# A change to a kernel

A Trainium2 kernel in Tile. Each change is traced through the code before it is run; then its result is given, and at the end why.

## The inputs

From the reference program:

~~~python
D_MODEL = 1024
BATCH = 1
SEQ = 256
DEPTH = 1
MLA_HEADS = 8
MLA_NOPE_DIM = 64
MLA_ROPE_DIM = 32
MLA_V_DIM = 64
MLA_Q_RANK = 256
MLA_KV_RANK = 128
MLA_WIDTH = MLA_HEADS * MLA_V_DIM
MOBA_HEADS = 8
MOBA_HEAD_DIM = 64
MOBA_WIDTH = MOBA_HEADS * MOBA_HEAD_DIM
MOBA_BLOCK = 256
MOBA_TOPK = 3
MOBA_Q_CHUNK = 16
ATTN_Q_BLOCK = 128
ROPE_THETA = 10000.0
EPS = 1e-6
N_BRANCHES = 2
IN_SIZES = (MLA_Q_RANK, MLA_KV_RANK, MLA_ROPE_DIM, MLA_WIDTH,
            MOBA_WIDTH, MOBA_WIDTH, MOBA_WIDTH, MOBA_WIDTH, N_BRANCHES * D_MODEL)
D_IN = MLA_Q_RANK + MLA_KV_RANK + MLA_ROPE_DIM + MLA_WIDTH + 4 * MOBA_WIDTH + N_BRANCHES * D_MODEL
kernel_name = "hybrid_mla_moba_gated_parallel"
_drawn_inputs = setup_inputs
def setup_inputs(seed: int = 0) -> dict:
    key = jax.random.key(seed)
    ks = jax.random.split(key, 20)
    def w(k, shape, fan_in, mult=1.0):
        return jax.random.normal(k, shape, jnp.float32) * (mult * fan_in ** -0.5)
    def gain(k, n):
        return 1.0 + 0.05 * jax.random.normal(k, (DEPTH, n), jnp.float32)
    x = jax.random.normal(ks[0], (BATCH, SEQ, D_MODEL), jnp.float32)
    c = jax.random.normal(ks[1], (BATCH, D_MODEL), jnp.float32)
    offset = jax.random.randint(ks[2], (BATCH, 1), 0, 1024, dtype=jnp.int32)
    positions = (offset + jnp.arange(SEQ, dtype=jnp.int32)[None, :]).astype(jnp.int32)
    return {
        "x": x,
        "c": c,
        "positions": positions,
        "w_ada": w(ks[3], (DEPTH, D_MODEL, 3 * D_MODEL), D_MODEL, 0.5),
        "b_ada": 0.01 * jax.random.normal(ks[4], (DEPTH, 3 * D_MODEL), jnp.float32),
        "g_pre": gain(ks[5], D_MODEL),
        "g_post": gain(ks[6], D_MODEL),
        "w_in": w(ks[7], (DEPTH, D_MODEL, D_IN), D_MODEL),
        "g_q_lat": gain(ks[8], MLA_Q_RANK),
        "w_uq": w(ks[9], (DEPTH, MLA_Q_RANK, MLA_HEADS * (MLA_NOPE_DIM + MLA_ROPE_DIM)), MLA_Q_RANK),
        "g_kv_lat": gain(ks[10], MLA_KV_RANK),
        "w_ukv": w(ks[11], (DEPTH, MLA_KV_RANK, MLA_HEADS * (MLA_NOPE_DIM + MLA_V_DIM)), MLA_KV_RANK),
        "w_o_mla": w(ks[12], (DEPTH, MLA_WIDTH, D_MODEL), MLA_WIDTH),
        "w_o_moba": w(ks[13], (DEPTH, MOBA_WIDTH, D_MODEL), MOBA_WIDTH),
        "b_merge": 0.01 * jax.random.normal(ks[14], (DEPTH, N_BRANCHES * D_MODEL), jnp.float32),
        "w_out": w(ks[15], (DEPTH, D_MODEL, D_MODEL), D_MODEL),
    }
def setup_inputs(seed=0):
    import zlib
    import numpy as np
    out = dict(_drawn_inputs(seed))
    spreads = {}
    factors = {'b_ada': 4.086, 'g_post': 3.644, 'g_q_lat': 8.0, 'g_kv_lat': 4.383, 'b_merge': 8.0}
    for name, (base, spread) in spreads.items():
        noise = np.random.default_rng([zlib.crc32(name.encode()), seed]).standard_normal(out[name].shape)
        drawn = base * np.exp(spread * noise) if base else spread * noise
        out[name] = __import__('jax').numpy.asarray(drawn.astype(out[name].dtype))
    for name, factor in factors.items():
        out[name] = (out[name] * factor).astype(out[name].dtype)
    return out
~~~

## The kernel

This version passes the check below. Lines that stand in the diff are not repeated here, as marked.

~~~python
from contextlib import ExitStack
import numpy as np
import concourse.bass as bass
import concourse.tile as tile
from concourse import mybir
from concourse._compat import with_exitstack
FT = mybir.dt.float32
FR = mybir.dt.float32r
I32 = mybir.dt.int32
AF = mybir.ActivationFunctionType
OP = mybir.AluOpType
AX = mybir.AxisListType
PSUM = bass.MemoryType.PSUM
P = 128
D = 1024
S = 256
H = 8
KT = D // P
EPS = 1e-6
# ... lines 20 to 27 stand in the diff
_TP = 2.0 * np.pi
_C1 = _cut(_TP, 12)
_C2 = _cut(_TP - _C1, 12)
_C3 = float(np.float32(_TP - _C1 - _C2))
@with_exitstack
def hybrid_layer_kernel(ctx: ExitStack, tc: tile.TileContext, x, cols, pos, cst, gpost, bgate,
                        wada, wadag, win1, win2, wuq, wukv, wo, wout, out):
    nc = tc.nc
    sb = ctx.enter_context(tc.tile_pool(name="sb", bufs=1))
# ... lines 37 to 78 stand in the diff
    G.memset(half_pi, float(np.float32(np.pi / 2)))
    mhalf = sb.tile([P, 4], FT, name="mhalf")
    G.memset(mhalf, -0.5)
    dummy = sb.tile([P, 1], FT, name="dummy")
# ... lines 83 to 112 stand in the diff
        for i in range(2):
            V.tensor_scalar(ac[i], r[:, i], sc[:, i:i + 1], None, op0=OP.mult)
# ... lines 115 to 137 stand in the diff
            held[0] += 1
# ... lines 139 to 165 stand in the diff
        V.tensor_scalar(xn[t], xs[:, t, :], rs[:, t:t + 1], None, op0=OP.mult)
        for g in range(2):
            b = bank(("tr", "sc")[g])
            for i in range(4):
                c0 = (4 * g + i) * P
                nc.tensor.transpose(b[:, i * P:(i + 1) * P], xn[t][:, c0:c0 + P], ident)
# ... lines 172 to 247 stand in the diff
        else:
            th = wk.tile([P, S], FT, name="th", bufs=2)
            act(th, o, AF.Tanh, scale=0.5)
# ... lines 251 to 268 stand in the diff
    vb = [vbt[:, t] for t in range(2)]
    va = [sb.tile([P, 512], FT, name=f"va{t}") for t in range(2)]
# ... lines 271 to 281 stand in the diff
            nc.tensor.transpose(b[:, i * P:(i + 1) * P], rr[w][:, t, i * P:(i + 1) * P], ident)
        act((qmT, kmT)[w][:, :, t * P:(t + 1) * P], b.rearrange("p (k n) -> p k n", k=4), AF.Copy)
    ssl = sb.tile([P, 4], FT, name="ssl")
    rsl = sb.tile([P, 4], FT, name="rsl")
    qlat = [sb.tile([P, 256], FT, name=f"qlat{t}") for t in range(2)]
    kvlat = [sb.tile([P, P], FT, name=f"kvlat{t}") for t in range(2)]
# ... lines 288 to 294 stand in the diff
    kl2 = sb.tile([P, S], FR, name="kl2")
    def lat_stats():
        sq = wk.tile([P, 512], FT, name="sq", tag="sq", bufs=1)
        for t in range(2):
            act(sq[:, :256], bA[t][:, 0:256], AF.Square, accum_out=ssl[:, 2 * t:2 * t + 1])
            act(sq[:, 256:384], bA[t][:, 256:384], AF.Square, accum_out=ssl[:, 2 * t + 1:2 * t + 2])
# ... lines 301 to 309 stand in the diff
        b = bank("tr")
        for t in range(2):
            for i in range(2):
                nc.tensor.transpose(b[:, i * S + t * P:i * S + (t + 1) * P], qlat[t][:, i * P:(i + 1) * P], ident)
        qlf = wk.tile([P, 2, S], FT, name="qlf", tag="sq", bufs=1)
        for i in range(2):
            act(qlf[:, i], b[:, i * S:(i + 1) * S], AF.Copy, scale=gq[:, i:i + 1])
        act(ql1, qlf, AF.Copy)
        V.tensor_tensor(ql2, qlf, ql1, op=OP.subtract)
        b = bank("tr")
        for t in range(2):
            nc.tensor.transpose(b[:, t * P:(t + 1) * P], kvlat[t], ident)
            nc.tensor.transpose(b[0:32, S + t * P:S + (t + 1) * P], kpe[:, t], ident)
        klf = wk.tile([P, S], FT, name="klf", tag="sq", bufs=1)
        act(klf, b[:, 0:S], AF.Copy, scale=gkv)
# ... lines 325 to 350 stand in the diff
            o = b[:, i * S:(i + 1) * S]
            for k in range(2):
# ... lines 353 to 358 stand in the diff
        for g in range(2):
            for t in range(2):
                nc.tensor.transpose(b[:, g * S + t * P:g * S + (t + 1) * P], qpe[:, t, g * P:(g + 1) * P], ident)
# ... lines 362 to 368 stand in the diff
            o = b[:, i * S:(i + 1) * S]
# ... lines 370 to 383 stand in the diff
    def scores(br, h):
        b = bank("sc")
        if br == "a":
            q, k, scale = qT[:, h], kT[:, h], 96.0 ** -0.5
        else:
            r0 = 64 * (h % 2)
# ... lines 390 to 396 stand in the diff
            a, e = (0, P) if t == 0 else (P, 3 * P)
            V.tensor_tensor_reduce(p[:, a:e], b[:, a:e], mask[:, (1 - t) * P:], scale=1.0, scalar=-3e38,
                                   op0=OP.add, op1=OP.max, accum_out=mx[:, t:t + 1])
        V.tensor_scalar(mx, mx, -scale, None, op0=OP.mult)
        for t in range(2):
            a, e = (0, P) if t == 0 else (P, 3 * P)
            act(p[:, a:e], p[:, a:e], AF.Exp, scale=scale, bias=mx[:, t:t + 1], accum_out=sm[:, t:t + 1])
        V.reciprocal(sm, sm)
        for t in range(2):
            a, e = (0, P) if t == 0 else (P, 3 * P)
            V.tensor_scalar(p[:, a:e], p[:, a:e], sm[:, t:t + 1], None, op0=OP.mult)
        pt[br, h] = p
    def p_tr(br, h):
        p = pt.pop((br, h))
        b = bank("tr")
        for i in range(3):
            nc.tensor.transpose(b[:, i * P:(i + 1) * P], p[:, i * P:(i + 1) * P], ident)
        pT = wk.tile([P, 384], FT, name="pT", bufs=4)
        act(pT, b[:, :384], AF.Copy)
        pTt[br, h] = pT
    def pv(br, m):
        v = va if br == "a" else vb
        b = bank("pv")
        for i in range(2):
            h = 2 * m + i
            mm(b[64 * i:64 * i + 64, 0:S], v[0][:, h * 64:h * 64 + 64], pTt[br, h][:, 0:S], start=True, stop=False,
               skip_group_check=True)
        for i in range(2):
            h = 2 * m + i
            mm(b[64 * i:64 * i + 64, P:S], v[1][:, h * 64:h * 64 + 64], pTt[br, h][:, S:384], start=False, stop=True,
               skip_group_check=True)
        if br not in u1:
            t1, t2 = ("qm", "km") if br == "a" else ("u1", "u2")
            u1[br] = sb.tile([P, 4, S], FR, name="u1" + br, tag=t1)
            u2[br] = sb.tile([P, 4, S], FR, name="u2" + br, tag=t2)
        u = wk.tile([P, S], FT, name="u", bufs=2)
        V.tensor_tensor(u, b[:, :S], sz[br, m], op=OP.mult)
        act(u1[br][:, m], u, AF.Copy)
        V.tensor_tensor(u2[br][:, m], u, u1[br][:, m], op=OP.subtract)
# ... lines 436 to 574 stand in the diff
    c = np.zeros((P, 416), np.float32)
    c[:, 0:32] = f
    c[:, 32:160] = np.eye(P, dtype=np.float32)
    i = np.arange(P)
    c[:, 288:416] = np.where(i[None, :] <= i[:, None], 0.0, -1e30)
    return c
def _layout(x, c, positions, w_ada, b_ada, g_pre, g_post, w_in, g_q_lat, w_uq, g_kv_lat, w_ukv,
            w_o_mla, w_o_moba, b_merge, w_out):
    A = np.ascontiguousarray
    def col(v):
        return v.reshape(-1, P).T
    def rows(w):
        return w.reshape(-1, P, w.shape[1])
    wa, wi = w_ada[0], w_in[0]
    cols = np.concatenate([col(c[0]), col(b_ada[0][:2 * D]), col(g_pre[0]), col(g_q_lat[0]),
                           col(g_kv_lat[0]), col(b_merge[0])], axis=1)
# ... lines 591 to 607 stand in the diff
             wukv=wukv, wo=wo, wout=wout)
    return {k: A(v) for k, v in d.items()}
def kernel(**inputs):
    import concourse.bacc as _bacc
    from concourse.bass_utils import run_bass_kernel_spmd as _run
    arrays = {f"in_{k}_dram": v for k, v in _layout(**{k: np.asarray(v) for k, v in inputs.items()}).items()}
    nc = _bacc.Bacc("TRN2", target_bir_lowering=False, num_devices=1)
# ... lines 615 to 621 stand in the diff
~~~

## The check

Each version is built for the chip and then run in the instruction-level simulator with its race detector on. The run must end, and the outputs must be finite and agree with the reference within bounds. A version can fail by a data race, a semaphore race, a deadlock, NaN or inf, wrong values, a read of memory that it has not written, or a refusal by the build. The simulator fills memory that was never written with NaN and refuses most reads of bytes that still belong to an earlier tile. Tile gives a tile its slot at its first write; tiles of one tag take their slots in the order in which the code first writes them, while other ready work may be reordered; a deadlock over slots is found when the kernel is built. The race detector takes semaphore waits and drains, with what follows from them, as order. Queue order serves between TensorE's matmuls and transposes, except in the row-tile case below; on another engine it does not order a compute instruction's write after an earlier compute instruction's read, whatever the distance. It also counts as data races, when nothing orders them, two engines on one PSUM bank and 32-partition quadrant, reads included; two matmuls from different row tiles of one tiling mode into one bank and quadrant; and two Pool instructions in which different Q7 cores both read or both write the same 16 partitions, the cores being counted from each operand's start partition. A wait on an engine's compute instruction covers its earlier compute instructions. Most reads of SBUF or PSUM bytes last written under another tensor's name are refused, padding included.

## Change 1, to the kernel above

~~~diff
--- before.py
+++ after.py
@@ -20,8 +20,8 @@
 N1 = 1952
 TWO_PI_HI = 6.28125 + 2.0 ** -9
 MAGIC = 1.5 * 2.0 ** 23
-ORDER = [("b", 0), ("b", 1), ("g", 0), ("b", 2), ("g", 1), ("b", 3), ("g", 2), ("g", 3), ("a", 0), ("g", 4), ("g", 5),
-         ("a", 1), ("g", 6), ("g", 7), ("a", 2), ("g", 8), ("g", 9), ("a", 3)] + [("g", i) for i in range(10, 16)]
+ORDER = ([("b", i) for i in range(4)] + [("g", 8 + i) for i in range(8)]
+         + [("a", 0), ("g", 0), ("a", 1), ("g", 1), ("a", 2), ("g", 2), ("a", 3)] + [("g", i) for i in range(3, 8)])
 def _cut(v, bits):
     m, e = np.frexp(v)
     return float(np.ldexp(np.floor(np.ldexp(m, bits)), int(e) - bits))
@@ -37,42 +37,34 @@
     rg = ctx.enter_context(tc.tile_pool(name="rg", bufs=3))
     wk = ctx.enter_context(tc.tile_pool(name="wk", bufs=2))
     ps = ctx.enter_context(tc.tile_pool(name="ps", bufs=2, space=PSUM))
-    ctx.enter_context(tc.manual_schedule())
     mm = nc.tensor.matmul
     act = nc.scalar.activation
     V = nc.vector
     G = nc.gpsimd
     def bank(tag):
         return ps.tile([P, 512], FT, name=tag)
-    xs = sb.tile([P, 2, D], FT, name="xs")
+    xs = sb.tile([P, 2, D], FT, name="xs", tag="xk")
     colt = sb.tile([P, 51], FT, name="colt")
     cstt = sb.tile([P, 416], FT, name="cstt")
     post = sb.tile([P, 2], I32, name="post")
     nc.sync.dma_start(colt, cols)
+    nc.sync.dma_start(post, pos)
+    nc.sync.dma_start(cstt, cst)
     for t in range(2):
         nc.sync.dma_start(xs[:, t, :], x[t * P:(t + 1) * P, :])
-    G.dma_start(post, pos)
-    G.dma_start(cstt, cst)
     invf = cstt[:, 0:32]
     ident = cstt[:, 32:160]
     mask = cstt[:, 160:416]
     c_col, bsh, bsc, gpre = colt[:, 0:8], colt[:, 8:24], colt[:, 16:24], colt[:, 24:32]
     gq, gkv, bm = colt[:, 32:34], colt[:, 34:35], colt[:, 35:51]
     raws, w1s, w2s = {}, {}, {}
-    RAW = 5
+    RAW, RING = 5, 5
     def raw(key, src, n=2048, parts=1):
         r = rg.tile([P, 2048], FT, name="raw", bufs=RAW)
-        st = n // parts
-        for i in range(parts):
-            nc.sync.dma_start(r[:, i * st:(i + 1) * st], src[:, i * st:(i + 1) * st])
+        cuts = [0, 1024, n] if parts == 2 else [0, n]
+        for c0, c1 in zip(cuts, cuts[1:]):
+            nc.sync.dma_start(r[:, c0:c1], src[:, c0:c1])
         raws[key] = r
-    def wtiles(key):
-        w1s[key] = rg.tile([P, 2048], FR, name="w1", bufs=2)
-        w2s[key] = rg.tile([P, 2048], FR, name="w2", bufs=2)
-    def split(key, a, b, eng=None):
-        r, w1, w2 = raws[key], w1s[key], w2s[key]
-        act(w1[:, a:b], r[:, a:b], AF.Copy)
-        (eng or V).tensor_tensor(w2[:, a:b], r[:, a:b], w1[:, a:b], op=OP.subtract)
     ones = sb.tile([P, P], FT, name="ones")
     G.memset(ones, 1.0)
     half_pi = sb.tile([P, 1], FT, name="half_pi")
@@ -83,30 +75,33 @@
     bmh = sb.tile([P, 16], FT, name="bmh")
     sc = sb.tile([P, 8], FT, name="sc")
     act(sc, c_col, AF.Tanh, scale=0.5)
+    act(dummy, half_pi, AF.Sin)
     V.scalar_tensor_tensor(sc, sc, 1.0, c_col, op0=OP.add, op1=OP.mult)
     V.tensor_scalar(sc, sc, 0.5, None, op0=OP.mult)
+    bg = sb.tile([P, 8], FT, name="bg")
+    V.scalar_tensor_tensor(bg, bsc, 1.0, gpre, op0=OP.add, op1=OP.mult)
+    V.tensor_scalar(bmh, bm, 0.5, None, op0=OP.mult)
     posf = sb.tile([P, 2], FT, name="posf")
     ang = sb.tile([P, 2, 32], FT, name="ang")
     kk = sb.tile([P, 2, 32], FT, name="kk")
     ssin = sb.tile([P, 2, 2, 32], FT, name="ssin")
     cos = sb.tile([P, 2, 32], FT, name="cos")
     def rope_angles():
-        V.tensor_copy(posf, post)
-        for t in range(2):
-            V.tensor_scalar(ang[:, t], invf, posf[:, t:t + 1], None, op0=OP.mult)
+        G.tensor_copy(posf, post)
+        for t in range(2):
+            G.tensor_scalar(ang[:, t], invf, posf[:, t:t + 1], None, op0=OP.mult)
         for step in (2.0 ** 24, 2.0 ** 12, 1.0):
-            V.tensor_scalar(kk, ang, float(1.0 / _TP), MAGIC * step, op0=OP.mult, op1=OP.add)
-            V.tensor_scalar(kk, kk, MAGIC * step, None, op0=OP.subtract)
+            G.tensor_scalar(kk, ang, float(1.0 / _TP), MAGIC * step, op0=OP.mult, op1=OP.add)
+            G.tensor_scalar(kk, kk, MAGIC * step, None, op0=OP.subtract)
             for cc in (_C1, _C2, _C3):
-                V.scalar_tensor_tensor(ang, kk, -cc, ang, op0=OP.mult, op1=OP.add)
+                G.scalar_tensor_tensor(ang, kk, -cc, ang, op0=OP.mult, op1=OP.add)
         fpi = 3.1415925
-        V.tensor_scalar(ang, ang, fpi, -fpi, op0=OP.min, op1=OP.max)
-        V.scalar_tensor_tensor(kk, ang, -1.0, ang, op0=OP.mult, op1=OP.max)
+        G.tensor_scalar(ang, ang, fpi, -fpi, op0=OP.min, op1=OP.max)
+        G.scalar_tensor_tensor(kk, ang, -1.0, ang, op0=OP.mult, op1=OP.max)
     def rope_tables():
         act(ssin[:, :, 0, :], ang, AF.Sin, scale=-1.0)
         act(ssin[:, :, 1, :], ang, AF.Sin)
         act(cos, kk, AF.Sin, scale=-1.0, bias=half_pi)
-        act(dummy, half_pi, AF.Tanh)
     def ada_dve(j):
         r = raws["ada", j].rearrange("p (k n) -> p k n", k=KT)
         ac = [wk.tile([P, 256], FT, name=f"acc{i}", tag=f"acc{i}", bufs=2) for i in range(2)]
@@ -115,23 +110,27 @@
         for k in range(2, KT):
             V.scalar_tensor_tensor(ac[k % 2], r[:, k], sc[:, k:k + 1], ac[k % 2], op0=OP.mult, op1=OP.add)
         release()
-        return ac
-    stream = ([(("f", 0), win2[0], 2048), (("uq", 0), wuq, 1536), (("ukv", 0), wukv, 1024)]
-              + [(("f", i), win2[i], 2048) for i in range(1, 12)]
-              + [(("o", i), wo[i], 2048) for i in range(4)]
-              + [(("out", i), wout[i], 2048) for i in range(4)])
-    loads = [(("ada", 0), wada[0], 2048)]
-    for j in range(KT):
-        loads.append((("w", j), win1[j], N1))
-        if j + 1 < KT:
-            loads.append((("ada", j + 1), wada[j + 1], 2048))
-    splits = []
-    for key, src, n in stream:
-        loads.append((key, src, n))
-        splits += [(key, a, min(a + 512, n)) for a in range(0, n, 512)]
+        V.tensor_tensor(ac[0], ac[0], ac[1], op=OP.add)
+        return ac[0]
+    stream = [(("w", j), win1[j], N1, 2) for j in range(KT)]
+    stream += [(("f", 0), win2[0], 2048, 1), (("f", 1), win2[1], 2048, 1), (("uq",), wuq, 1536, 1),
+               (("ukv",), wukv, 1024, 1)]
+    stream += [(("f", i), win2[i], 2048, 1) for i in range(2, 12)]
+    stream += [(("o" + "ba"[i // 2], i % 2), wo[i], 2048, 1) for i in range(4)]
+    stream += [(("out", i // 2, i % 2), wout[i], 2048, 1) for i in range(4)]
+    loads = [(("ada", 0), wada[0], 2048, 1)]
+    splits, order = [], []
+    for key, src, n, parts in stream:
+        if key[0] == "w" and key[1] + 1 < KT:
+            loads.append((("ada", key[1] + 1), wada[key[1] + 1], 2048, 1))
+        loads.append((key, src, n, parts))
+        for i, c0 in enumerate(range(0, n, 1024)):
+            m = min(1024, n - c0)
+            order.append(key + (i,))
+            splits += [(key + (i,), key, c0, a, min(a + 512, m), c0 + m == n) for a in range(0, m, 512)]
         if key[0] == "f" and key[1] >= 8:
-            loads.append((("g", key[1] - 8), wadag[key[1] - 8], 2048))
-    held = [0]
+            loads.append((("g", key[1] - 8), wadag[key[1] - 8], 2048, 1))
+    held, finished = [0], set()
     def pump():
         while loads and held[0] < RAW:
             raw(*loads.pop(0))
@@ -139,27 +138,46 @@
     def release():
         held[0] -= 1
         pump()
-    def split_some(n):
-        for _ in range(n):
-            if not splits:
-                return
-            k, a, b = splits.pop(0)
-            if a == 0:
-                wtiles(k)
-            split(k, a, b)
-            if not splits or splits[0][0] != k:
-                release()
-    def split_to(key):
-        while any(x[0] == key for x in splits):
-            split_some(1)
+    def split_one():
+        if not splits:
+            return False
+        u, key, c0, a, b, end = splits[0]
+        if a == 0:
+            i = order.index(u)
+            if i >= RING and order[i - RING] not in finished:
+                return False
+            w1s[u] = rg.tile([P, 1024], FR, name="w1", bufs=RING)
+            w2s[u] = rg.tile([P, 1024], FR, name="w2", bufs=RING)
+        splits.pop(0)
+        r = raws[key][:, c0 + a:c0 + b]
+        act(w1s[u][:, a:b], r, AF.Copy)
+        eng = G if key[0] == "w" and a else V
+        eng.tensor_tensor(w2s[u][:, a:b], r, w1s[u][:, a:b], op=OP.subtract)
+        if end and b == min(1024, b) and (not splits or splits[0][1] != key):
+            release()
+        return True
+    def split_ahead():
+        while split_one():
+            pass
+    def weights(u, k=None):
+        while any(x[0] == u for x in splits):
+            assert split_one(), u
+        w = w1s[u], w2s[u]
+        if k is None:
+            return w
+        return tuple(x.rearrange("p (k n) -> p k n", k=k) for x in w)
+    def done_with(*us):
+        finished.update(us)
+        split_ahead()
     pump()
     xnT = sb.tile([P, KT, S], FT, name="xnT", tag="big0")
     ss = sb.tile([P, 2], FT, name="ss")
     rs = sb.tile([P, 2], FT, name="rs")
-    scr = wk.tile([P, D], FT, name="scr", tag="scr", bufs=1)
+    scr = xnT.rearrange("p k n -> p (k n)")[:, 0:D]
     xn = {}
     for t in range(2):
         act(scr, xs[:, t, :], AF.Square, accum_out=ss[:, t:t + 1])
+    for t in range(2):
         V.tensor_scalar(rs[:, t:t + 1], ss[:, t:t + 1], 1.0 / D, EPS, op0=OP.mult, op1=OP.add)
         G.tensor_tensor(rs[:, t:t + 1], rs[:, t:t + 1], mhalf[:, 0:1], op=OP.pow)
         xn[t] = wk.tile([P, D], FT, name="xn", tag="xn", bufs=2)
@@ -172,76 +190,71 @@
             act(xnT[:, 4 * g:4 * g + 4, t * P:(t + 1) * P], b.rearrange("p (k n) -> p k n", k=4), AF.Copy)
     h1 = sb.tile([P, KT, S], FR, name="h1", tag="hy1")
     h2 = sb.tile([P, KT, S], FR, name="h2", tag="hy2")
+    rope_angles()
     acc0 = ada_dve(0)
     bQ = [bank("acc") for _ in range(2)]
     bK = [bank("sc") for _ in range(2)]
     bA = [bank("tr") for _ in range(2)]
     bV = [bank("pv") for _ in range(2)]
-    accs = [(bQ[0], 0, 416, 512), (bQ[1], 1, 416, 512), (bK[0], 0, 928, 512), (bK[1], 1, 928, 512),
-            (bA[0], 0, 0, 416), (bA[1], 1, 0, 416), (bV[0], 0, 1440, 512), (bV[1], 1, 1440, 512)]
+    accs = [(bQ[0], 0, 0, 512, 0), (bQ[1], 1, 0, 512, 0), (bK[0], 0, 512, 512, 0), (bK[1], 1, 512, 512, 0),
+            (bA[0], 0, 0, 416, 1), (bA[1], 1, 0, 416, 1), (bV[0], 0, 416, 512, 1), (bV[1], 1, 416, 512, 1)]
     def ada_cols(j, ac):
         c0 = 416 + 2 * j
         for i in range(2):
-            for k in range(2):
-                mm(bA[0][:, c0 + i:c0 + i + 1], ac[k][:, i * P:(i + 1) * P], ones[:, 0:1],
-                   start=(j == 0 and i == 0 and k == 0), stop=(k == 1), skip_group_check=True)
+            mm(bA[0][:, c0 + i:c0 + i + 1], ac[:, i * P:(i + 1) * P], ones[:, 0:1],
+               start=(j == 0 and i == 0), stop=True, skip_group_check=True)
         ab = wk.tile([P, 2], FT, name="ab", bufs=2)
         hf = wk.tile([P, S], FT, name="hf", tag="hf", bufs=2)
-        V.tensor_tensor(ab, bA[0][:, c0:c0 + 2], bsh[:, j:j + 9:8], op=OP.add)
-        V.tensor_scalar(ab[:, 1:2], ab[:, 1:2], 1.0, gpre[:, j:j + 1], op0=OP.add, op1=OP.mult)
+        act(ab[:, 0:1], bA[0][:, c0:c0 + 1], AF.Identity, bias=bsh[:, j:j + 1])
+        act(ab[:, 1:2], bA[0][:, c0 + 1:c0 + 2], AF.Identity, scale=gpre[:, j:j + 1], bias=bg[:, j:j + 1])
         act(hf, xnT[:, j], AF.Identity, scale=ab[:, 1:2], bias=ab[:, 0:1])
         act(h1[:, j], hf, AF.Copy)
-        V.tensor_tensor(h2[:, j], hf, h1[:, j], op=OP.subtract)
-    def split_in(j):
-        wtiles(("w", j))
-        for a, b, e in ((416, 928, V), (928, 1440, G), (0, 416, V), (1440, 1952, G)):
-            split(("w", j), a, b, e)
-        release()
+        (G if j else V).tensor_tensor(h2[:, j], hf, h1[:, j], op=OP.subtract)
     def proj(j, which, lst):
-        w1, w2 = w1s["w", j], w2s["w", j]
-        ha, wa = ((h1, w1), (h2, w1), (h1, w2))[which]
-        for b, t, o, n in lst:
+        for b, t, o, n, u in lst:
+            w1, w2 = weights(("w", j, u))
+            ha, wa = ((h1, w1), (h2, w1), (h1, w2))[which]
             mm(b[:, :n], ha[:, j, t * P:(t + 1) * P], wa[:, o:o + n],
                start=(j == 0 and which == 0 and b is not bA[0]),
                stop=(j == KT - 1 and which == 2), skip_group_check=True)
+    for i in range(8):
+        mm(bV[0][:, :P], ones, ones, start=True, stop=True)
     ada_cols(0, acc0)
-    split_in(0)
-    for j in range(KT):
-        if j + 1 < KT:
-            nacc = ada_dve(j + 1)
-            if j == 1:
-                rope_angles()
-            proj(j, 0, accs)
-            proj(j, 1, accs)
-            ada_cols(j + 1, nacc)
-            proj(j, 2, accs)
-            split_in(j + 1)
-            if j == 2:
-                rope_tables()
-        else:
-            split_some(4)
-            for a in accs:
-                for wh in range(3):
-                    proj(j, wh, [a])
+    for j in range(KT - 1):
+        if j == 0:
+            acc = ada_dve(1)
+            split_ahead()
+        if j == 3:
+            act(dummy, half_pi, AF.Tanh)
+        proj(j, 0, accs)
+        if j:
+            ada_cols(j + 1, acc)
+        proj(j, 1, accs)
+        if j == 0:
+            ada_cols(j + 1, acc)
+        if j + 2 < KT:
+            acc = ada_dve(j + 2)
+        proj(j, 2, accs)
+        done_with(("w", j, 0), ("w", j, 1))
+        if j == 0:
+            rope_tables()
     tg = [sb.tile([P, 8, S], FT, name=f"tg{i}") for i in range(2)]
     sz = {}
-    V.tensor_scalar(bmh, bm, 0.5, None, op0=OP.mult)
     fcount = [0]
     def F():
         i = fcount[0]
         if i >= 24:
             return
         fcount[0] += 1
-        key = ("f", i // 2)
-        w1 = w1s[key].rearrange("p (k n) -> p k n", k=KT)
-        w2 = w2s[key].rearrange("p (k n) -> p k n", k=KT)
+        key = ("f", i // 2, i % 2)
+        w1, w2 = weights(key, KT)
         b = bank("acc")
         o = b[:, :S]
-        c0 = (i % 2) * P
         for k in range(KT):
-            mm(o, w1[:, k, c0:c0 + P], h1[:, k], start=(k == 0), stop=False)
-            mm(o, w1[:, k, c0:c0 + P], h2[:, k], start=False, stop=False)
-            mm(o, w2[:, k, c0:c0 + P], h1[:, k], start=False, stop=(k == KT - 1))
+            mm(o, w1[:, k], h1[:, k], start=(k == 0), stop=False)
+            mm(o, w1[:, k], h2[:, k], start=False, stop=False)
+            mm(o, w2[:, k], h1[:, k], start=False, stop=(k == KT - 1))
+        done_with(key)
         kind, m = ORDER[i]
         if kind == "g":
             act(tg[m // 8][:, m % 8], o, AF.Tanh, scale=0.5, bias=bmh[:, m:m + 1])
@@ -251,18 +264,18 @@
             z = wk.tile([P, S], FT, name="sz", bufs=5)
             V.scalar_tensor_tensor(z, th, 1.0, o, op0=OP.add, op1=OP.mult)
             sz[kind, m] = z
-    def rope_nat(b, t, n, fs, name):
+    def rope_nat(b, t, n, fs, dst, eng):
         hd = n // 2
-        src = b.rearrange("p (h a f) -> p h a f", a=2, f=n // 2)
+        src = b.rearrange("p (h a f) -> p h a f", a=2, f=hd)
+        dst = dst.rearrange("p (h a f) -> p h a f", a=2, f=hd)
         nh = src.shape[1]
         cb = cos[:, t, None, None, ::fs].to_broadcast([P, nh, 2, hd])
-        mw = wk.tile([P, 2, nh, 2, hd], FT, name=name + "m", tag="scr", bufs=1)
-        m1, m2 = mw[:, 0], mw[:, 1]
-        V.tensor_tensor(m1, src, cb, op=OP.mult)
+        m2 = wk.tile([P, nh, 2, hd], FT, name="m2", tag="m2", bufs=2)
+        V.tensor_tensor(dst, src, cb, op=OP.mult)
         for i in range(2):
             sn = ssin[:, t, i, None, ::fs].to_broadcast([P, nh, hd])
             V.tensor_tensor(m2[:, :, i], src[:, :, 1 - i], sn, op=OP.mult)
-        return m1, m2
+        eng.tensor_tensor(dst, dst, m2, op=OP.add)
     qmT = sb.tile([P, 4, S], FT, name="qmT", tag="qm")
     kmT = sb.tile([P, 4, S], FT, name="kmT", tag="km")
     vbt = sb.tile([P, 2, 512], FT, name="vbt", tag="vg")
@@ -271,11 +284,10 @@
     rr = {}
     def moba_rope(w, t):
         b = (bQ, bK)[w][t]
-        m1, m2 = rope_nat(b, t, 64, 1, "mb")
         if w not in rr:
             rr[w] = wk.tile([P, 2, 512], FT, name="rr", tag="xn", bufs=2)
         r = rr[w][:, t]
-        G.tensor_tensor(r.rearrange("p (h a f) -> p h a f", a=2, f=32), m1, m2, op=OP.add)
+        rope_nat(b, t, 64, 1, r, G)
     def moba_tr(w, t):
         b = bank("tr")
         for i in range(4):
@@ -288,7 +300,7 @@
     kpe = sb.tile([P, 2, 32], FT, name="kpe")
     qpe = sb.tile([P, 2, 256], FT, name="qpe")
     qT = sb.tile([96, H, S], FT, name="qT", tag="big0")
-    kT = sb.tile([96, H, S], FT, name="kT", tag="kT")
+    kT = sb.tile([96, H, S], FT, name="kT", tag="xk")
     ql1 = sb.tile([P, 2, S], FR, name="ql1")
     ql2 = sb.tile([P, 2, S], FR, name="ql2")
     kl1 = sb.tile([P, S], FR, name="kl1")
@@ -301,9 +313,9 @@
         V.tensor_scalar(rsl[:, 0:4:2], ssl[:, 0:4:2], 1.0 / 256, EPS, op0=OP.mult, op1=OP.add)
         V.tensor_scalar(rsl[:, 1:4:2], ssl[:, 1:4:2], 1.0 / 128, EPS, op0=OP.mult, op1=OP.add)
         G.tensor_tensor(rsl, rsl, mhalf, op=OP.pow)
-        for t in range(2):
-            m1, m2 = rope_nat(bA[t][:, 384:416], t, 32, 2, "kp")
-            V.tensor_tensor(kpe[:, t].rearrange("p (h a f) -> p h a f", a=2, f=16), m1, m2, op=OP.add)
+    def lat_evac():
+        for t in range(2):
+            rope_nat(bA[t][:, 384:416], t, 32, 2, kpe[:, t], V)
             act(qlat[t], bA[t][:, 0:256], AF.Copy, scale=rsl[:, 2 * t:2 * t + 1])
             act(kvlat[t], bA[t][:, 256:384], AF.Copy, scale=rsl[:, 2 * t + 1:2 * t + 2])
     def lat_tr():
@@ -325,26 +337,29 @@
         act(kl1, klf, AF.Copy)
         V.tensor_tensor(kl2, klf, kl1, op=OP.subtract)
         act(kT[64:96, 0], b[0:32, S:2 * S], AF.Copy)
-        G.tensor_copy(kT[64:96, 1:H], kT[64:96, 0:1].to_broadcast([32, H - 1, S]))
-    def nope_evac(dst, b, m):
+        V.tensor_copy(kT[64:96, 1:H], kT[64:96, 0:1].to_broadcast([32, H - 1, S]))
+    def nope_evac(dst, b, m, dve=False):
         for i in range(2):
             src = b[i * 64:(i + 1) * 64, :].rearrange("p (g n) -> p g n", g=2)
+            if dve:
+                V.tensor_copy(dst[0:64, 2 * m + i:2 * m + i + 3:2], src)
+                continue
             act(dst[0:64, 2 * m + i:2 * m + i + 3:2], src, AF.Copy)
     def uq_pe():
-        w1, w2 = (w["uq", 0][:, :1536].rearrange("p (k n) -> p k n", k=2) for w in (w1s, w2s))
+        w1, w2 = (w.rearrange("p (k n) -> p k n", n=256) for w in weights(("uq", 1)))
         b = bank("pv")
         for t in range(2):
             o = b[:, t * 256:(t + 1) * 256]
             for k in range(2):
                 lq1, lq2 = ql1[:, k, t * P:(t + 1) * P], ql2[:, k, t * P:(t + 1) * P]
-                mm(o, lq1, w1[:, k, 512:768], start=(k == 0), stop=False)
-                mm(o, lq1, w2[:, k, 512:768], start=False, stop=False)
-                mm(o, lq2, w1[:, k, 512:768], start=False, stop=(k == 1))
-        for t in range(2):
-            m1, m2 = rope_nat(b[:, t * 256:(t + 1) * 256], t, 32, 2, "qp")
-            G.tensor_tensor(qpe[:, t].rearrange("p (h a f) -> p h a f", a=2, f=16), m1, m2, op=OP.add)
+                mm(o, lq1, w1[:, k], start=(k == 0), stop=False)
+                mm(o, lq1, w2[:, k], start=False, stop=False)
+                mm(o, lq2, w1[:, k], start=False, stop=(k == 1))
+        done_with(("uq", 1))
+        for t in range(2):
+            rope_nat(b[:, t * 256:(t + 1) * 256], t, 32, 2, qpe[:, t], G)
     def uq_nope(g):
-        w1, w2 = (w["uq", 0][:, :1536].rearrange("p (k n) -> p k n", k=2) for w in (w1s, w2s))
+        w1, w2 = weights(("uq", 0), 2)
         b = bank("pv")
         for i in range(2):
             c0 = (2 * g + i) * P
@@ -353,6 +368,8 @@
                 mm(o, w1[:, k, c0:c0 + P], ql1[:, k], start=(k == 0), stop=False)
                 mm(o, w1[:, k, c0:c0 + P], ql2[:, k], start=False, stop=False)
                 mm(o, w2[:, k, c0:c0 + P], ql1[:, k], start=False, stop=(k == 1))
+        if g:
+            done_with(("uq", 0))
         nope_evac(qT, b, 2 * g)
     def qpe_tr():
         b = bank("tr")
@@ -362,7 +379,7 @@
         for i in range(4):
             act(qT[64:96, i:i + 5:4], b[32 * i:32 * i + 32, :].rearrange("p (g n) -> p g n", g=2), AF.Copy)
     def ukv_nope(g):
-        w1, w2 = w1s["ukv", 0], w2s["ukv", 0]
+        w1, w2 = weights(("ukv", 0))
         b = bank("pv")
         for i in range(2):
             c0 = (2 * g + i) * P
@@ -370,14 +387,16 @@
             mm(o, w1[:, c0:c0 + P], kl1, start=True, stop=False)
             mm(o, w1[:, c0:c0 + P], kl2, start=False, stop=False)
             mm(o, w2[:, c0:c0 + P], kl1, start=False, stop=True)
-        nope_evac(kT, b, 2 * g)
+        nope_evac(kT, b, 2 * g, True)
     def ukv_v(t):
-        w1, w2 = w1s["ukv", 0], w2s["ukv", 0]
+        w1, w2 = weights(("ukv", 0))
         b = bank("pv")
         k1, k2 = kl1[:, t * P:(t + 1) * P], kl2[:, t * P:(t + 1) * P]
         mm(b, k1, w1[:, 512:1024], start=True, stop=False)
         mm(b, k1, w2[:, 512:1024], start=False, stop=False)
         mm(b, k2, w1[:, 512:1024], start=False, stop=True)
+        if t:
+            done_with(("ukv", 0))
         act(va[t], b, AF.Copy)
     u1, u2 = {}, {}
     pt, pTt = {}, {}
@@ -390,7 +409,7 @@
             q, k, scale = qmT[r0:r0 + 64, h // 2], kmT[r0:r0 + 64, h // 2], 64.0 ** -0.5
         mm(b[:, 0:P], q[:, 0:P], k[:, 0:P], start=True, stop=True)
         mm(b[:, P:3 * P], q[:, P:S], k, start=True, stop=True)
-        p = wk.tile([P, 384], FT, name="p", bufs=3)
+        p = wk.tile([P, 384], FT, name="p", tag="p", bufs=3)
         mx = wk.tile([P, 2], FT, name="mx", bufs=3)
         sm = wk.tile([P, 2], FT, name="sm", bufs=3)
         for t in range(2):
@@ -436,139 +455,162 @@
     gt = {}
     def ada_gate(i):
         r = raws["g", i].rearrange("p (k n) -> p k n", k=KT)
-        if not gt:
+        if "acc" not in gt:
             gt["acc"] = sb.tile([P, D], FT, name="gacc", tag="vg")
         a = gt["acc"][:, i * 256:(i + 1) * 256]
-        V.tensor_scalar(a, r[:, 0], sc[:, 0:1], None, op0=OP.mult)
+        G.tensor_scalar(a, r[:, 0], sc[:, 0:1], None, op0=OP.mult)
         for k in range(1, KT):
-            V.scalar_tensor_tensor(a, r[:, k], sc[:, k:k + 1], a, op0=OP.mult, op1=OP.add)
+            G.scalar_tensor_tensor(a, r[:, k], sc[:, k:k + 1], a, op0=OP.mult, op1=OP.add)
         release()
+    def ada_gate_load():
+        gt["post"] = wk.tile([P, D], FT, name="gpt", tag="xn", bufs=2)
+        gt["b"] = wk.tile([1, D], FT, name="bgt", tag="xn", bufs=2)
+        nc.sync.dma_start(gt["post"], bass.AP(tensor=gpost.tensor, offset=gpost.offset, ap=[[0, P], [1, D]]))
+        nc.sync.dma_start(gt["b"], bgate)
     def ada_gate_out():
-        gpt = wk.tile([P, D], FT, name="gpt", tag="xn", bufs=2)
-        bgt = wk.tile([1, D], FT, name="bgt", tag="xn", bufs=2)
-        nc.sync.dma_start(gpt, bass.AP(tensor=gpost.tensor, offset=gpost.offset, ap=[[0, P], [1, D]]))
-        nc.sync.dma_start(bgt, bgate)
+        gpt, bgt = gt["post"], gt["b"]
         gacc = gt["acc"]
-        gg = gt["gg"] = sb.tile([P, D], FT, name="gg", tag="kT")
-        V.tensor_tensor(gacc[0:1], gacc[0:1], bgt, op=OP.add)
+        gg = gt["gg"] = gpt
+        G.tensor_tensor(gacc[0:1], gacc[0:1], bgt, op=OP.add)
         for i in range(2):
             b = bank("pv")
             mm(b, ones, gacc[:, i * 512:(i + 1) * 512], start=True, stop=True)
             V.tensor_tensor(gg[:, i * 512:(i + 1) * 512], b, gpt[:, i * 512:(i + 1) * 512], op=OP.mult)
-    def ahead(n=2):
-        split_some(n)
-    for t in range(2):
-        moba_rope(0, t)
-        moba_rope(1, t)
+    def oproj(br, m):
+        key = ("o" + br, m // 4, m // 2 % 2)
+        w1, w2 = weights(key, 4)
+        b = bank("pv" if br == "a" and m % 2 else "acc")
+        c0 = (m % 2) * P
+        o = b[:, :S]
+        for k in range(4):
+            mm(o, w1[:, k, c0:c0 + P], u1[br][:, k], start=(k == 0), stop=False)
+            mm(o, w1[:, k, c0:c0 + P], u2[br][:, k], start=False, stop=False)
+            mm(o, w2[:, k, c0:c0 + P], u1[br][:, k], start=False, stop=(k == 3))
+        if m % 2:
+            done_with(key)
+        if br == "b":
+            V.scalar_tensor_tensor(tg[1][:, m], tg[1][:, m], 1.0, o, op0=OP.add, op1=OP.mult)
+            return
+        yy = wk.tile([P, S], FT, name="yy", tag="hf", bufs=2)
+        V.scalar_tensor_tensor(yy, tg[0][:, m], 1.0, o, op0=OP.add, op1=OP.mult)
+        V.tensor_tensor(yy, yy, tg[1][:, m], op=OP.add)
+        act(y1[:, m], yy, AF.Copy)
+        G.tensor_tensor(y2[:, m], yy, y1[:, m], op=OP.subtract)
+    fillers = [F] * 24 + [lambda m=m: oproj("b", m) for m in range(8)]
+    def fill(n=1):
+        for _ in range(n):
+            if fillers:
+                fillers.pop(0)()
+    j = KT - 1
+    def last(lst):
+        for a in lst:
+            for wh in range(3):
+                proj(j, wh, [a])
+    last(accs[0:4])
+    done_with(("w", j, 0))
+    last(accs[4:6])
     lat_stats()
+    for w in range(2):
+        for t in range(2):
+            moba_rope(w, t)
+    lat_evac()
+    last(accs[6:8])
+    done_with(("w", j, 1))
     for t in range(2):
         act(vb[t], bV[t], AF.Copy)
-    F(); ahead(1)
-    F(); ahead(2)
-    for t in range(2):
-        moba_tr(0, t)
-        moba_tr(1, t)
+    fill()
     lat_tr()
+    fill()
+    moba_tr(0, 0)
+    moba_tr(1, 0)
+    fill()
+    moba_tr(0, 1)
+    moba_tr(1, 1)
+    uq_pe()
     scores("b", 0)
-    split_to(("uq", 0))
-    uq_pe(); uq_nope(0); uq_nope(1)
+    fill()
+    uq_nope(0)
     scores("b", 1)
-    split_to(("ukv", 0))
+    uq_nope(1)
     p_tr("b", 0)
-    ukv_nope(0); ukv_nope(1); qpe_tr()
-    ukv_v(0); ukv_v(1)
-    split_to(("f", 1))
-    heads = [("b", h) for h in range(2, 8)] + [("a", h) for h in range(8)]
-    prev = ("b", 1)
-    gi = 0
+    scores("b", 2)
+    p_tr("b", 1)
+    pv("b", 0)
+    fill()
+    ukv_nope(0)
+    scores("b", 3)
+    p_tr("b", 2)
+    fill()
+    ukv_nope(1)
+    ukv_v(0)
+    qpe_tr()
+    ukv_v(1)
+    heads = [("b", h) for h in range(4, 8)] + [("a", h) for h in range(8)]
+    prev = ("b", 3)
     done = []
-    def tail_of(pr):
-        p_tr(*pr)
-        if pr[1] % 2 == 1:
-            done.append((pr[0], pr[1] // 2))
     for n, hd in enumerate(heads):
-        F()
-        if fcount[0] % 2 == 1:
-            split_some(4)
         scores(*hd)
-        if n % 2 == 1 or n in (0, 4, 8, 12, 2, 6):
-            F()
-            if fcount[0] % 2 == 1:
-                split_some(4)
+        fill()
         if done:
             pv(*done.pop(0))
-        tail_of(prev)
+        p_tr(*prev)
+        if prev[1] % 2 == 1:
+            done.append((prev[0], prev[1] // 2))
         prev = hd
-        if n in (9, 10, 11, 12):
-            ada_gate(gi)
-            gi += 1
-    while fcount[0] < 24:
-        split_to(("f", fcount[0] // 2))
-        F()
-    tail_of(prev)
-    while done:
+        if n % 4:
+            fill()
+        if n == 5:
+            ada_gate_load()
+        if 6 <= n < 10:
+            ada_gate(n - 6)
+    if done:
         pv(*done.pop(0))
+    fill(2)
+    p_tr(*prev)
+    fill(1)
+    pv("a", 3)
+    fill(8)
+    ada_gate_out()
     y1 = sb.tile([P, 8, S], FR, name="y1", tag="hy1")
     y2 = sb.tile([P, 8, S], FR, name="y2", tag="hy2")
     for m in range(8):
-        key = ("o", m // 2)
-        if m % 2 == 0:
-            split_to(key)
-        w1, w2 = (w[key].rearrange("p (b k n) -> p b k n", b=2, k=4) for w in (w1s, w2s))
-        b = bank("acc")
-        c0 = (m % 2) * P
-        for bi, br in enumerate("ab"):
-            o = b[:, bi * S:(bi + 1) * S]
-            for k in range(4):
-                mm(o, w1[:, bi, k, c0:c0 + P], u1[br][:, k], start=(k == 0), stop=False)
-                mm(o, w1[:, bi, k, c0:c0 + P], u2[br][:, k], start=False, stop=False)
-                mm(o, w2[:, bi, k, c0:c0 + P], u1[br][:, k], start=False, stop=(k == 3))
-        ga = wk.tile([P, S], FT, name="ga", tag="acc0", bufs=2)
-        gb = wk.tile([P, S], FT, name="gb", tag="acc1", bufs=2)
-        yy = wk.tile([P, S], FT, name="yy", tag="hf", bufs=2)
-        V.scalar_tensor_tensor(ga, tg[0][:, m], 1.0, b[:, 0:S], op0=OP.add, op1=OP.mult)
-        V.scalar_tensor_tensor(gb, tg[1][:, m], 1.0, b[:, S:2 * S], op0=OP.add, op1=OP.mult)
-        V.tensor_tensor(yy, ga, gb, op=OP.add)
-        act(y1[:, m], yy, AF.Copy)
-        V.tensor_tensor(y2[:, m], yy, y1[:, m], op=OP.subtract)
-        split_some(2)
-        if m == 2:
-            ada_gate_out()
+        oproj("a", m)
+    xr = sb.tile([P, 2, D], FT, name="xr", tag="xk")
+    for t in range(2):
+        nc.sync.dma_start(xr[:, t, :], x[t * P:(t + 1) * P, :])
     ygt = sb.tile([P, 2, D], FT, name="ygt", tag="big0")
     yg = [ygt[:, t] for t in range(2)]
     sq = wk.tile([P, 512], FT, name="sq", tag="sq", bufs=1)
     s4 = sb.tile([P, 4], FT, name="s4")
     r4 = sb.tile([P, 2], FT, name="r4")
     banks = {}
-    for nh in range(2):
-        for kg in range(2):
-            key = ("out", 2 * nh + kg)
-            split_to(key)
-            w1, w2 = (w[key].rearrange("p (k n) -> p k n", k=4) for w in (w1s, w2s))
-            for t in range(2):
-                if kg == 0:
-                    banks[nh, t] = bank(("sc", "tr")[nh])
-                b = banks[nh, t]
-                for k in range(4):
-                    ya, yb = (y[:, 4 * kg + k, t * P:(t + 1) * P] for y in (y1, y2))
-                    mm(b, ya, w1[:, k], start=(kg == 0 and k == 0), stop=False)
-                    mm(b, ya, w2[:, k], start=False, stop=False)
-                    mm(b, yb, w1[:, k], start=False, stop=(kg == 1 and k == 3))
-                if kg == 1:
-                    c = slice(nh * 512, nh * 512 + 512)
-                    act(sq, b, AF.Square, accum_out=s4[:, 2 * t + nh:2 * t + nh + 1])
-                    V.tensor_tensor(yg[t][:, c], b, gt["gg"][:, c], op=OP.mult)
-                    if nh == 1:
-                        r = r4[:, t:t + 1]
-                        V.tensor_tensor(r, s4[:, 2 * t:2 * t + 1], s4[:, 2 * t + 1:2 * t + 2], op=OP.add)
-                        V.tensor_scalar(r, r, 1.0 / D, 16.0 * EPS, op0=OP.mult, op1=OP.add)
-                        G.tensor_tensor(r, r, mhalf[:, 0:1], op=OP.pow)
-                        for i in range(2):
-                            c = slice(i * 512, i * 512 + 512)
-                            V.scalar_tensor_tensor(yg[t][:, c], yg[t][:, c], r, xs[:, t, c], op0=OP.mult, op1=OP.add)
-                            nc.sync.dma_start(out[t * P:(t + 1) * P, c], yg[t][:, c])
-            if kg == 0 and nh == 0:
-                pass
+    units = [(0, kg, t) for kg in range(2) for t in range(2)] + [(1, kg, t) for t in range(2) for kg in range(2)]
+    for nh, kg, t in units:
+        if kg == 0:
+            banks[nh, t] = bank(("sc", "tr")[nh])
+        b = banks[nh, t]
+        for k in range(4):
+            w1, w2 = weights(("out", nh, kg, k // 2), 2)
+            ya, yb = (y[:, 4 * kg + k, t * P:(t + 1) * P] for y in (y1, y2))
+            mm(b, ya, w1[:, k % 2], start=(kg == 0 and k == 0), stop=False)
+            mm(b, ya, w2[:, k % 2], start=False, stop=False)
+            mm(b, yb, w1[:, k % 2], start=False, stop=(kg == 1 and k == 3))
+            if t and k % 2:
+                done_with(("out", nh, kg, k // 2))
+        if kg == 1:
+            c = slice(nh * 512, nh * 512 + 512)
+            act(sq, b, AF.Square, accum_out=s4[:, 2 * t + nh:2 * t + nh + 1])
+            V.tensor_tensor(yg[t][:, c], b, gt["gg"][:, c], op=OP.mult)
+            r = r4[:, t:t + 1]
+            if nh == 0:
+                V.tensor_scalar(r, s4[:, 2 * t:2 * t + 1], 1.0 / D, 16.0 * EPS, op0=OP.mult, op1=OP.add)
+                continue
+            V.scalar_tensor_tensor(r, s4[:, 2 * t + 1:2 * t + 2], 1.0 / D, r, op0=OP.mult, op1=OP.add)
+            G.tensor_tensor(r, r, mhalf[:, 0:1], op=OP.pow)
+            for i in range(2):
+                c = slice(i * 512, i * 512 + 512)
+                V.scalar_tensor_tensor(yg[t][:, c], yg[t][:, c], r, xr[:, t, c], op0=OP.mult, op1=OP.add)
+                nc.sync.dma_start(out[t * P:(t + 1) * P, c], yg[t][:, c])
 _C_INS = ["cols", "pos", "cst", "gpost", "bgate", "wada", "wadag", "win1", "win2", "wuq", "wukv", "wo", "wout"]
 def _constants():
     f = (np.float32(10000.0) ** (-np.arange(32, dtype=np.float32) / np.float32(32))).astype(np.float32)
@@ -591,17 +633,17 @@
     ss = np.stack([rows(wa[:, :D]).reshape(KT, P, KT, P), rows(wa[:, D:2 * D]).reshape(KT, P, KT, P)], axis=3)
     wada = ss.transpose(2, 1, 0, 3, 4).reshape(KT, P, 2048)
     wadag = rows(wa[:, 2 * D:]).reshape(KT, P, 4, 256).transpose(2, 1, 0, 3).reshape(4, P, 2048)
-    win1 = rows(np.concatenate([wi[:, :416], wi[:, 928:2464]], axis=1))
+    win1 = rows(np.concatenate([wi[:, 928:1952], wi[:, :416], wi[:, 1952:2464]], axis=1))
     first = dict(a=416, b=2464, g=2976)
     w2c = np.concatenate([wi[:, first[k] + m * P:first[k] + (m + 1) * P] for k, m in ORDER], axis=1)
-    win2 = rows(w2c).reshape(KT, P, 12, 256).transpose(2, 1, 0, 3).reshape(12, P, 2048)
+    win2 = rows(w2c).reshape(KT, P, 12, 2, P).transpose(2, 1, 3, 0, 4).reshape(12, P, 2048)
     uq = w_uq[0].reshape(2, P, H, 96)
-    uq = np.concatenate([uq[..., :64].reshape(2, P, 512), uq[..., 64:].reshape(2, P, 256)], axis=2)
-    wuq = uq.transpose(1, 0, 2).reshape(P, 1536)
+    wuq = np.concatenate([uq[..., :64].transpose(1, 0, 2, 3).reshape(P, 1024),
+                          uq[..., 64:].transpose(1, 0, 2, 3).reshape(P, 512)], axis=1)
     uk = w_ukv[0].reshape(P, H, P)
     wukv = np.concatenate([uk[..., :64].reshape(P, 512), uk[..., 64:].reshape(P, 512)], axis=1)
-    wo = np.stack([rows(w_o_mla[0]), rows(w_o_moba[0])], axis=0).reshape(2, 4, P, 4, 256)
-    wo = wo.transpose(3, 2, 0, 1, 4).reshape(4, P, 2048)
+    wo = np.stack([rows(w_o_moba[0]), rows(w_o_mla[0])], axis=0).reshape(2, 4, P, 2, 2, 256)
+    wo = wo.transpose(0, 3, 2, 4, 1, 5).reshape(4, P, 2048)
     wout = rows(w_out[0]).reshape(2, 4, P, 2, 512).transpose(3, 0, 2, 1, 4).reshape(4, P, 2048)
     d = dict(x=x[0], cols=cols, pos=positions[0].reshape(2, P).T, cst=_constants(), gpost=g_post[0][None],
              bgate=b_ada[0][None, 2 * D:], wada=wada, wadag=wadag, win1=win1, win2=win2, wuq=wuq,
@@ -615,7 +657,7 @@
     args = [nc.dram_tensor(k, v.shape, mybir.dt.from_np(v.dtype), kind="ExternalInput").ap()
             for k, v in arrays.items()]
     args.append(nc.dram_tensor("out_0_dram", (S, D), FT, kind="ExternalOutput").ap())
-    with tile.TileContext(nc) as tc:
+    with tile.TileContext(nc, schedule_with_timeline_sim=True) as tc:
         hybrid_layer_kernel(tc, *args)
     r = _run(nc, [arrays], core_ids=[0])
     return r.results[0]["out_0_dram"].reshape(1, S, D)
~~~

### Trace

1. Hunks in order.
   - `ORDER` is permuted.
   - `manual_schedule` goes. `xs` takes tag `xk`, and `post`/`cst` load on sync.
   - `wtiles`/`split` go.
   - `bg` is new, and rope angles move to G.
   - The weight ring becomes 5 units of `[P,1024]` for `w1` and `w2`, paced by `finished`.
   - `scr` aliases `xnT`.
   - `accs` and `ada_cols` are rewritten, and warm-up matmuls go to `bV[0]`.
   - The rope result goes into `dst`, with `m2` as scratch. `kT` is in `xk`, and V does some evacuations.
   - The gate moves to G, with `gg` = `gpt`.
   - `oproj` is per branch, and `fillers` fill the head loop.
   - `xr` reloads x, and the output loop uses `units`.
   - Host layouts change, and `TileContext` schedules with the timeline sim.

2. Space, in bytes per partition, rounded up to 32.
   - sb large: four 8192 (`xk`, `big0`, `hy1`, `hy2`) = 32768; `tg` 16384; `qm`, `km`, `vg` 12288; `va` 4096; `qlat`+`kvlat` 3072; `ql*`+`kl*` 6144; `kpe`+`qpe` 2304; `u1`, `u2` 8192. Sum 85248.
   - sb small: 2688 + 1280 + 192 = 4160. sb total 89408.
   - wk: `xn` 8192, acc 4096, `ab` 64, `hf` 2048, `th` 2048, `sz` 5120, `m2` 4096, `sq` 2048, `p` 4608, `mx`/`sm` 192, `pT` 6144, `u` 2048. Sum 40704.
   - rg: 5·8192 + 2·5·4096 = 81920.
   - Total 212032 against about 212,800, so it fits by about 800. The old sum was 32 less: ring 8192 smaller, separate `kT` 8192 larger, no `bg`.

3. Weight ring. Units w are 0..15, f00 16, f01 17, f10 18, f11 19, uq0 20, uq1 21, ukv0 22, f20 23. Before j=0, `split_ahead` makes units 0..4 and stops at 5, because unit 0 is unfinished. `done_with` at j=0 allows 5 and 6. At the last j, finishing 14 and 15 allows 19 and 20. Could `uq_pe`, called after only three F calls, trip `assert split_one()`? Unit 21 needs 16, which F0 finished. ukv0 needs 17, f20 needs 18, f21 needs 19 (F3) and f30 needs uq0. All are finished when asked for.

4. Raw ring of 5. The start loads ada0, ada1, w0, ada2, w1. After `ada_dve(0)` and `(1)` the loads reach w2, so unit 4 finds `raws["w",2]`. At `done_with` of trip j, 2j+11 entries are loaded and w(j+3) is number 2j+8. Late on, g0..g3 can hold four slots, with f11 in the fifth; the `o` loads follow as slots are released. `ada_gate` at n=6..9 frees them. No missing key or slot cycle appears.

5. `end` release: a key's last chunk satisfies `splits[0][1] != key`, while a 512 boundary inside the last unit does not. There is one release per key.

6. Fill order. F0..F3 give `sz` b0..b3, with F3 before `pv("b",0)`. F12 (n=3), F14, F16 and F18 give a0..a3. The sixth `sz` tile needs b0 gone and the eighth needs b2, read at n=3. `pv` a0 comes at n=7, after F12. F23 falls at n=10, then `oproj("b")`, whose `u1["b"]` was completed by `pv` b3 at n=5. It scales `tg[1]`, from F4..F11. `oproj("a")` comes after all of them.

7. Shared tags. `vbt` is last read at n=5 and `gacc` is first written at n=6. `qm`/`km` are last read by scores b7 (n=3), and `u1["a"]` starts at n=7. `xn`: both `rr` tiles are transposed before `ada_gate_load`. `xk`: `xs` ends with `xn`, `kT` with scores a7, then `xr` comes. `hy1`/`hy2` follow F23. Every older tile's last use is written before the next tile's first write.

8. Layouts. `win1` is now q 0..511, k 512..1023, latents 416, v 512. `accs` uses unit 0 at 0 and 512, and unit 1 at 0 and 416. `win2` units are 8×128. uq unit 1 has 512 written columns; `n=256` gives four k and only 0 and 1 are read. `wo` is branch, load, P, unit, k, 256, matching `key` and `c0`. `wout` puts two k of 512 in a unit. For nh=1 four out units stay open in a ring of five.

9. Arithmetic. `ab[:,1]` = a·g + (bsc+1)·g equals the old form. `r` gets 1/D·s0 + 16·EPS, then 1/D·s1, the same sum. `scr` lies in `xnT` under its own name and is overwritten by the copies.

10. Written bits in `bA[0]`. Only `start=(j == 0 and i == 0)` clears that bank. Could a projection run ahead now that the schedule is free? `proj(0,…)` reads `h1[:,0]`, made from both columns of `ada_cols(0)`, so data orders it. Later `ada_cols` touch fresh columns. The warm-up in `bV[0]` is overwritten by the j=0 `start`.

11. Two groups share one bank in `uq_pe`, `uq_nope` and `ukv_nope`, where the first group's `ql2`/`kl2` matmuls may become ready late. If the second group's `start=True` went between them, it would clear the first's bits and lose a partial sum (the Trainium skill's PSUM page). Dependencies inside a tile are kept per bank, and TensorE pairs there get queue order, which holds the written sequence. The printed lines rest on that tracking, so a risk stays.

12. Engines. G operands are all SBUF and start at partition 0, so equal cores serve equal partitions. V reads PSUM in `nope_evac` from partitions 0 or 64, with one PSUM input each. The bias and scale `[P,1]` operands are written earlier. `gg` in place is elementwise.

13. Weighing: ring, slots, layouts and space close by count. The riskiest new access is the second group's `start=True` in a shared bank under the free scheduler, closed by the per-bank order of step 11. The forecast is that the version passes.

Verdict before the run: it passes the check (chance of passing: 76 in 100).

### Result

The version was refused by the build.

~~~text
ValueError: I-153: Engine Pool is invalid for TensorScalarPtr instruction. Must be DVE. A scalar_tensor_tensor runs only on the Vector engine (DVE), and the compiler refuses the program. Use nc.vector.scalar_tensor_tensor
  line 661, in kernel: hybrid_layer_kernel(tc, *args)
  line 193, in hybrid_layer_kernel: rope_angles()
  line 97, in rope_angles: G.scalar_tensor_tensor(ang, kk, -cc, ang, op0=OP.mult, op1=OP.add)
~~~

## Trying a fix

The message refuses `G.scalar_tensor_tensor(ang, kk, -cc, ang, ...)` at its line 97, reached from `rope_angles()` at line 193: the instruction, named TensorScalarPtr there, must run on DVE, not Pool. The change turned `V` into `G` on that line. Pool calls before it, `tensor_copy` and `tensor_scalar` with pointer `posf`, were accepted, so the fault is the three-operand form. Step 12 checked operand placement, not whether the engine has the instruction. The same slip stands twice more: the `kk` line closing `rope_angles`, and the `k` loop of `ada_gate`. A repair must put these three lines on Vector. Splitting `ada_gate`'s line into two Pool operations would need a product tile of 1024 bytes, while step 2 leaves about 800. The accepted Pool operations stay.

~~~diff
--- before.py
+++ after.py
@@ -95,8 +95,8 @@
             G.tensor_scalar(kk, kk, MAGIC * step, None, op0=OP.subtract)
             for cc in (_C1, _C2, _C3):
-                G.scalar_tensor_tensor(ang, kk, -cc, ang, op0=OP.mult, op1=OP.add)
+                V.scalar_tensor_tensor(ang, kk, -cc, ang, op0=OP.mult, op1=OP.add)
         fpi = 3.1415925
         G.tensor_scalar(ang, ang, fpi, -fpi, op0=OP.min, op1=OP.max)
-        G.scalar_tensor_tensor(kk, ang, -1.0, ang, op0=OP.mult, op1=OP.max)
+        V.scalar_tensor_tensor(kk, ang, -1.0, ang, op0=OP.mult, op1=OP.max)
     def rope_tables():
         act(ssin[:, :, 0, :], ang, AF.Sin, scale=-1.0)
@@ -461,5 +461,5 @@
         G.tensor_scalar(a, r[:, 0], sc[:, 0:1], None, op0=OP.mult)
         for k in range(1, KT):
-            G.scalar_tensor_tensor(a, r[:, k], sc[:, k:k + 1], a, op0=OP.mult, op1=OP.add)
+            V.scalar_tensor_tensor(a, r[:, k], sc[:, k:k + 1], a, op0=OP.mult, op1=OP.add)
         release()
     def ada_gate_load():
~~~

All three refused forms now run on Vector, with unchanged arithmetic and no new tile. `ang`, `kk` and `gacc` pass between Pool and Vector, and Tile orders those accesses by its dependencies. The space total stays 212032. The build stopped at the first rope angles, so everything after line 193 remains untried: slots, the weight ring and the shared banks under the free schedule. Those counts closed in the trace, which favours a pass. Chance of passing: 70 in 100.

The patched version passed the check.

The pass confirms that Pool takes the `G.tensor_scalar` lines, for this build; the patched version was not run on a chip. The patch cures the fault and gives up Pool execution of the three lines: ten instructions in `rope_angles`, 28 in four `ada_gate` calls. "A repair must put these three lines on Vector" and "would need a product tile" are false: `r[:, k]` could hold the product in place.

## Why change 1 failed

The rule, given by the message, is that `scalar_tensor_tensor` exists only on the Vector engine, whatever the memory and partitions of its operands. Before the change `rope_angles` issued the same arithmetic through `V`, and that protected it. The build stopped at the first such instruction and so never reached the ones in `ada_gate`.

On a chip. The build refuses this version, so no program exists and nothing reaches a chip.

The trace in hindsight. Step 12 went wrong. It closed engine legality with "G operands are all SBUF and start at partition 0", which tests memory and partitions but never whether Pool accepts the instruction. Step 1 had recorded "rope angles move to G", and step 12 did not list the calls that moved. In the printed lines the before-kernel used `G` only for `memset`, `tensor_copy`, `tensor_tensor` and DMA starts, and kept every `scalar_tensor_tensor` on `V`. Of the two kinds of call that were new on Pool, the patched version shows that `G.tensor_scalar` is accepted; `G.scalar_tensor_tensor` is not.

Step 4 also counts loosely. The loads run ada0, ada1, w0, ada2, w1, ada3, w2, ada4, w3, so w3 is number 9 counted from one. The step's "2j+8" is right counted from zero up to w6, but w7, with no ada load directly before it, is then number 15 and not 16. On entry to the `done_with` of trip 0, 10 are loaded; the 11th comes with the release inside it. The key is present either way.

The risk left open in step 11 did not decide the first result, since the build stopped before those matmuls were written. The patched version keeps them and passes the check.

To carry over. When a change moves operations from the Vector engine to GpSimd, list each moved instruction kind and check that Pool accepts it, apart from its operands' memory and partitions; `scalar_tensor_tensor` is refused there.
